# A change to a kernel

A Trainium2 kernel in Tile. Each change is traced through the code before it is run; then its result is given, and at the end why.

## The inputs

From the reference program:

~~~python
D_MODEL = 1024
BATCH = 1
SEQ = 512
DEPTH = 2
CHUNK = 64
D_RWKV = D_MODEL // 2
HEAD_SIZE = 64
N_HEADS = D_RWKV // HEAD_SIZE
D_DECAY_LORA = max(32, int(round(1.8 * D_MODEL ** 0.5 / 32)) * 32)
D_AAA_LORA = max(32, int(round(1.8 * D_MODEL ** 0.5 / 32)) * 32)
D_MV_LORA = max(32, int(round(0.7 * D_MODEL ** 0.5 / 32)) * 32)
D_GATE_LORA = max(32, int(round(0.6 * D_MODEL ** 0.8 / 32)) * 32)
D_POOL = D_MODEL // 2
POOL_WINDOWS = (2, 4, 8, 16)
N_POOL_GROUPS = len(POOL_WINDOWS)
POOL_GROUP = D_POOL // N_POOL_GROUPS
D_FF = ((8 * D_MODEL // 3 + 255) // 256) * 256
N_SHIFT = 3 * D_RWKV + D_DECAY_LORA + D_AAA_LORA + D_GATE_LORA
N_IN = N_SHIFT + D_POOL + 2 * D_MODEL
N_MOD = 6 * D_MODEL
EPS_RMS = 1e-6
EPS_GN = 64e-5
kernel_name = "hybrid_rwkv7_multipool_adaln_trunk"
_drawn_inputs = setup_inputs
def setup_inputs(seed: int = 0) -> dict:
    key = jax.random.key(seed)
    ks = iter(jax.random.split(key, 32))
    f32 = jnp.float32
    def nrm(shape, s):
        return jax.random.normal(next(ks), shape, f32) * s
    def uni(shape, lo, hi):
        return jax.random.uniform(next(ks), shape, f32, lo, hi)
    L, Lv = DEPTH, DEPTH - 1
    return {
        "x": nrm((BATCH, SEQ, D_MODEL), 1.0),
        "c": nrm((BATCH, D_MODEL), 1.0),
        "ada_w": nrm((L, D_MODEL, N_MOD), 0.5 * D_MODEL ** -0.5),
        "ada_b": nrm((L, N_MOD), 0.1),
        "norm1_g": 1.0 + nrm((L, D_MODEL), 0.1),
        "w_in": nrm((L, D_MODEL, N_IN), D_MODEL ** -0.5),
        "v_down": nrm((Lv, D_MODEL, D_MV_LORA), D_MODEL ** -0.5),
        "mu_shift": uni((L, N_SHIFT), 0.0, 1.0),
        "mu_v": uni((Lv, D_MV_LORA), 0.0, 1.0),
        "w0": uni((L, D_RWKV), -6.0, -1.0),
        "w_up": nrm((L, D_DECAY_LORA, D_RWKV), 0.5 * D_DECAY_LORA ** -0.5),
        "a0": nrm((L, D_RWKV), 0.1),
        "a_up": nrm((L, D_AAA_LORA, D_RWKV), 0.5 * D_AAA_LORA ** -0.5),
        "v0": nrm((Lv, D_RWKV), 0.1),
        "v_up": nrm((Lv, D_MV_LORA, D_RWKV), 0.5 * D_MV_LORA ** -0.5),
        "g_up": nrm((L, D_GATE_LORA, D_RWKV), D_GATE_LORA ** -0.5),
        "k_k": 0.85 + nrm((L, D_RWKV), 0.05),
        "k_a": 1.0 + nrm((L, D_RWKV), 0.05),
        "r_k": nrm((L, N_HEADS, HEAD_SIZE), 0.1),
        "lnx_g": 1.0 + nrm((L, D_RWKV), 0.1),
        "lnx_b": nrm((L, D_RWKV), 0.02),
        "pool_w": nrm((L, N_POOL_GROUPS, POOL_GROUP, POOL_GROUP), POOL_GROUP ** -0.5),
        "pool_scale": 1.0 + nrm((L, D_POOL), 0.1),
        "proj_a": nrm((L, D_RWKV, D_MODEL), D_RWKV ** -0.5),
        "proj_b": nrm((L, D_POOL, D_MODEL), D_POOL ** -0.5),
        "w_out": nrm((L, D_MODEL, D_MODEL), D_MODEL ** -0.5),
        "norm2_g": 1.0 + nrm((L, D_MODEL), 0.1),
        "w_gu": nrm((L, D_MODEL, 2 * D_FF), D_MODEL ** -0.5),
        "w_down": nrm((L, D_FF, D_MODEL), D_FF ** -0.5),
        "final_g": 1.0 + nrm((D_MODEL,), 0.1),
    }
def setup_inputs(seed=0):
    import zlib
    import numpy as np
    out = dict(_drawn_inputs(seed))
    spreads = {}
    factors = {'v_down': 2.925,
     'mu_v': 6.544,
     'w_up': 8.0,
     'a0': 8.0,
     'v0': 8.0,
     'v_up': 2.981,
     'k_k': 5.308,
     'k_a': 5.143,
     'lnx_g': 4.264,
     'lnx_b': 8.0}
    for name, (base, spread) in spreads.items():
        noise = np.random.default_rng([zlib.crc32(name.encode()), seed]).standard_normal(out[name].shape)
        drawn = base * np.exp(spread * noise) if base else spread * noise
        out[name] = __import__('jax').numpy.asarray(drawn.astype(out[name].dtype))
    for name, factor in factors.items():
        out[name] = (out[name] * factor).astype(out[name].dtype)
    return out
~~~

## The kernel

This version passes the check below. Parts that the changes do not touch are left out, as marked.

~~~python
import itertools
import math
from contextlib import ExitStack
import numpy as np
import concourse.bacc as bacc
import concourse.bass as bass
import concourse.tile as tile
from concourse import mybir
from concourse.bass_utils import run_bass_kernel_spmd
F32 = mybir.dt.float32
F32R = mybir.dt.float32r
AF = mybir.ActivationFunctionType
ALU = mybir.AluOpType
PSUM = bass.MemoryType.PSUM
DRAM = bass.MemoryType.DRAM
P = 128
D = 1024
S = 512
L = 2
KC = D // P
FF = 2816
FC = FF // P
NJ = 4
C = 64
NC_ = S // C
N_SHIFT = 1824
N_POOL = 512
WINDOWS = (2, 4, 8, 16)
PAD = 16
DECAY = math.exp(-0.5)
EPS_RMS = 1e-6
EPS_GN = 64e-5
O_R, O_K, O_V, O_WL, O_GL = 0, 512, 1024, 1536, 1664
LORA, GL, GV, POOL0, KRV0, GATE0 = 0, 1, 2, 3, 7, 19
N_CH = 35
COLS = {}
def _layout():
    at = 0
    for l in range(L):
        for name, n in (
            ("ada_b", 48), ("norm1_g", 8), ("mu", 15), ("w0", 4), ("a0", 4), ("v0", 4),
            ("k_k", 4), ("k_a", 4), ("r_k", 4), ("lnx_g", 4), ("lnx_b", 4),
            ("pool_scale", 4), ("norm2_g", 8),
        ):
            COLS[name, l] = at
            at += n
    COLS["final_g"] = at
    return at + 8
N_COLS = _layout()
PARS = [(0, slice(0, C), slice(C, P)), (1, slice(C, P), slice(0, C))]
SOME = (1, 1)
NORM = (16, 4)
EARLY = (5, 6, 4, 4)
HEAD = (2, 3, 0)
SLOT = (
# ... lines 56 to 58 left out
SOLVE = (51, 2)
CHAIN = (1, 2, 1, 1)
ALL = slice(0, S)
HALVES = (slice(0, S // 2), slice(S // 2, S))
CST = {"ident": (0, 128), "block": (128, 128), "mask": (256, 128), "reset": (384, 512), "count": (896, 64)}
N_CST = 960
def constants():
    cst = np.zeros((P, N_CST), np.float32)
    p = np.arange(P)
    cst[:, 0:128] = np.eye(P)
    cst[:, 128:256] = (p[:, None] // C) == (p[None, :] // C)
    s, t = (p % C)[:, None], np.arange(C)[None, :]
    cst[:, 256:320] = s < t
    cst[:, 320:384] = s <= t
    cst[:, 384:896] = (np.arange(S) % C != 0)[None, :]
    for g, w in enumerate(WINDOWS):
        cst[:, 896 + 16 * g : 912 + 16 * g] = (1.0 / np.minimum(np.arange(1, 17), w))[None, :]
    return cst
class Trunk:
    def __init__(self, ctx, tc, a, out):
        self.ctx, self.tc, self.nc, self.a, self.out = ctx, tc, tc.nc, a, out
        self.pinned, self.last = False, None
        nc = self.nc
        pool = lambda **k: ctx.enter_context(self.pool(**k))
        self.const = pool(name="const", bufs=1)
        self.wraw = pool(name="wraw", bufs=4)
        self.whl = pool(name="whl", bufs=2)
        self.hp = pool(name="hp", bufs=1)
        self.psum = pool(name="psum", bufs=4, space=PSUM)
        self.dram = pool(name="dram", bufs=1, space=DRAM)
        self.cst = self.const.tile([P, N_CST], F32, name="cst")
        self.cols = self.const.tile([P, N_COLS], F32, name="cols")
        self.ones = self.const.tile([P, P], F32, name="ones")
        self.blockr = self.const.tile([P, P], F32R, name="blockr")
        self.mean = self.const.tile([P, 1], F32, name="mean")
        self.eps = self.const.tile([P, 2], F32, name="eps")
        self.mods = [self.const.tile([P, 48], F32, name=f"mods{l}") for l in range(L)]
        self.gsc = [self.const.tile([P, 16], F32, name=f"gsc{l}") for l in range(L)]
        self.omka = [self.const.tile([P, 4], F32, name=f"omka{l}") for l in range(L)]
        self.xs = [self.dram.tile([P, S], F32, name=f"xs{k}") for k in range(KC)]
        self.vf = [self.dram.tile([P, S], F32, name=f"vf{j}") for j in range(NJ)]
    def pool(self, **k):
        if "space" in k:
            return self.tc.tile_pool(**k)
        return self.tc.tile_pool(reuse_waits="tile", **k)
    def c(self, name):
        at, n = CST[name]
        return self.cst[:, at : at + n]
    def col(self, key, i, rows=slice(0, P)):
        at = COLS[key] + i
        return self.cols[rows, at : at + 1]
    def acc(self):
        return self.psum.tile([P, S], F32, tag="acc", name="acc")
    def m(self):
        return self.psum.tile([P, S], F32, tag="m", name="m")
    def weights(self, src, engine=None, pool=None):
        nc = self.nc
        raw = self.wraw.tile([P, 1024], F32, tag="raw", name="raw")
        nc.sync.dma_start(raw, src)
        hi = (pool or self.whl).tile([P, 1024], F32R, tag="whi", name="whi")
        lo = (pool or self.whl).tile([P, 1024], F32R, tag="wlo", name="wlo")
        nc.scalar.copy(hi, raw)
        (engine or nc.vector).tensor_tensor(lo, raw, hi.bitcast(F32), ALU.subtract)
        return hi, lo
    def weights_in(self, l, i, engine=None, pool=None):
        if i != GV:
            return self.weights(self.a["w_in"][l, i], engine, pool)
        nc = self.nc
        raw = self.wraw.tile([P, 1024], F32, tag="raw", name="raw")
        nc.sync.dma_start(raw, self.a["w_in"][l, i])
        both = (pool or self.whl).tile([P, 1024], F32R, tag="whi", name="whi")
        cut = lambda t, at: t.rearrange("p (k n) -> p k n", n=P)[:, :, at : at + C]
        nc.scalar.copy(cut(both, 0), cut(raw, 0))
        (engine or nc.vector).tensor_tensor(cut(both, C), cut(raw, C), cut(both, 0).bitcast(F32), ALU.subtract)
        return both, None
    def mm(self, *args, transpose=False, **k):
        tensor = self.nc.tensor
        i = (tensor.transpose if transpose else tensor.matmul)(*args, **k).ins
        if self.pinned and self.last:
            order = mybir.DependencyInfo(mybir.DependencyClass.NoSync, mybir.DependencyReason.DATA)
            self.tc.add_manual_dep(i, self.last.name, order, reason="order")
        self.last = i
    def block(self, ps, w, i, hi, lo, start, stop):
        if w[1] is None:
            passes = [(ps, P, hi), (ps[0:C], C, lo)]
            for n, (o, m, x) in enumerate(passes if start else passes[::-1]):
                self.mm(o, w[0][:, i * P : i * P + m], x, start=start and n == 0, stop=stop and n == 1)
            return
        wh, wl = w[0][:, i * P : (i + 1) * P], w[1][:, i * P : (i + 1) * P]
        self.mm(ps, wh, hi, start=start, stop=False)
        self.mm(ps, wh, lo, start=False, stop=False)
        self.mm(ps, wl, hi, start=False, stop=stop)
    def split(self, hi, lo, x, engine=None):
        nc = self.nc
        nc.scalar.copy(hi, x)
        (engine or nc.vector).tensor_tensor(lo, x, hi.bitcast(F32), ALU.subtract)
    def rows(self, l, i, pool=None):
        raw = (pool or self.wraw).tile([P, 1024], F32, tag="raw", name="raw")
        self.nc.sync.dma_start(raw, self.a["ada"][l, i])
        return raw
    def modulation(self, l, which, raws=None):
        nc = self.nc
        b = COLS["ada_b", l]
        for i in which:
            raw = raws[i] if raws else self.rows(l, i)
            nc.vector.tensor_tensor_reduce(
                out=raw, in0=raw, in1=self.cact, scale=1.0, scalar=self.cols[:, b + i : b + i + 1],
                op0=ALU.mult, op1=ALU.add, accum_out=self.mods[l][:, i : i + 1],
            )
    def some(self, n):
        for _ in range(n):
            if self.todo:
                l, i = self.todo.pop(0)
                self.modulation(l, [i])
    def gains(self, l, which, lo=0, hi=KC):
        nc = self.nc
        g = COLS[("norm1_g", "norm2_g")[which], l]
        at = 24 * which + 8
        nc.vector.scalar_tensor_tensor(
            out=self.gsc[l][:, 8 * which + lo : 8 * which + hi], in0=self.mods[l][:, at + lo : at + hi],
            scalar=1.0, in1=self.cols[:, g + lo : g + hi], op0=ALU.add, op1=ALU.mult,
        )
    def start(self):
        nc, a = self.nc, self.a
        self.cact = self.const.tile([P, D], F32, name="cact")
        nc.sync.dma_start(self.cact, a["c"].partition_broadcast(P))
        nc.sync.dma_start(self.cols, a["cols"])
        nc.sync.dma_start(self.cst, a["cst"])
        nc.gpsimd.memset(self.ones, 1.0)
        nc.scalar.copy(self.blockr, self.c("block"))
        nc.gpsimd.memset(self.mean, 1.0 / D)
        nc.gpsimd.memset(self.eps[:, 0:1], EPS_RMS)
        nc.gpsimd.memset(self.eps[:, 1:2], EPS_GN)
        nc.scalar.activation(self.cact, self.cact, AF.Silu)
        self.sqrt_soon()
        for l in range(L):
            k = COLS["k_a", l]
            nc.gpsimd.tensor_scalar(
                self.omka[l], self.cols[:, k : k + 4], -1.0, 1.0, ALU.mult, ALU.add
            )
    def sqrt_soon(self):
        t = self.const.tile([P, 2], F32, tag="soon", name="soon")
        self.tc.keep_in_program_order(self.nc.scalar.activation(t, self.eps, AF.Sqrt))
    def square(self, x, k, hs):
        nc = self.nc
        if k == 0:
            self.ssum = self.tmp.tile([P, S], F32, tag="ssum", name="ssum", bufs=1)
            nc.scalar.activation(self.ssum[:, hs], x[:, hs], AF.Square)
        else:
            sq = self.tmp.tile([P, S], F32, tag="sq", name="sq", bufs=2)
            nc.scalar.activation(sq[:, hs], x[:, hs], AF.Square)
            nc.vector.tensor_tensor(self.ssum[:, hs], self.ssum[:, hs], sq[:, hs], ALU.add)
    def rstd(self, hs, between=lambda: None):
        nc = self.nc
        n = (hs.stop - hs.start) // P
        st = self.m()
        for w in range(n):
            at = hs.start + w * P
            self.mm(st[:, w : w + 1], self.ssum[:, at : at + P], self.mean, start=True, stop=True)
        r = self.tmp.tile([P, 4], F32, tag="r4", name="r4", bufs=2)
        nc.scalar.activation(r[:, 0:n], st[:, 0:n], AF.Sqrt, bias=self.eps[:, 0:1])
        nc.vector.reciprocal(r[:, 0:n], r[:, 0:n])
        dg = self.tmp.tile([P, S], F32, tag="sq", name="dg", bufs=2)
        for w in range(n):
            nc.vector.tensor_scalar(
                dg[:, w * P : (w + 1) * P], self.c("ident"), r[:, w : w + 1], None, ALU.mult
            )
        between()
        rb = st[:, 0 : n * P]
        self.mm(rb, self.ones, dg[:, 0 : n * P], start=True, stop=True)
        return rb
    def new_h(self):
        self.h = [
            (
                self.hp.tile([P, S], F32R, tag=f"hh{k}", name="hh"),
                self.hp.tile([P, S], F32R, tag=f"hl{k}", name="hl"),
            )
            for k in range(KC)
        ]
    def modulated(self, l, which, x, rb, k, hs):
        nc = self.nc
        n = hs.stop - hs.start
        t = self.tmp.tile([P, S], F32, tag="nt", name="nt", bufs=2)[:, 0:n]
        nc.vector.tensor_tensor(t, x[:, hs], rb, ALU.mult)
        h = self.tmp.tile([P, S], F32, tag="nh", name="nh", bufs=2)[:, 0:n]
        sh = self.mods[l][:, 24 * which + k : 24 * which + k + 1]
        g = self.gsc[l][:, 8 * which + k : 8 * which + k + 1]
        self.behind = nc.vector.tensor_scalar(h, t, g, sh, ALU.mult, ALU.add)
        hi, lo = self.h[k]
        nc.scalar.copy(hi[:, hs], h)
        (nc.gpsimd if k % 2 else nc.vector).tensor_tensor(lo[:, hs], h, hi[:, hs].bitcast(F32), ALU.subtract)
    def residual(self, m, ps, l, which, x, hs):
        nc = self.nc
        at = 16 + 24 * which + m
        nc.vector.scalar_tensor_tensor(
            out=x[:, hs], in0=ps[:, hs], scalar=self.mods[l][:, at : at + 1], in1=x[:, hs],
            op0=ALU.mult, op1=ALU.add,
        )
        self.square(x, m, hs)
    def stream(self, items, bank=None):
        ws = [self.weights(*items[0][0])] if items else []
        for i, (_, done) in enumerate(items):
            if i + 1 < len(items):
                ws.append(self.weights(*items[i + 1][0]))
            ps = (bank or self.acc)()
            for k in range(KC):
                self.block(ps, ws[i], k, *self.h[k], k == 0, k == KC - 1)
                if k == KC - 1:
                    done(ps)
                yield
    def go(self, stream, n=None):
        while n is None or n > 0:
            if next(stream, self) is self:
                return
            n = n and n - 1
    def outer(self, banks, ws, hs):
        for k in range(KC):
            hi, lo = self.h[k]
            for ps, w in zip(banks, ws):
                self.block(ps[:, hs], w, k, hi[:, hs], lo[:, hs], k == 0, k == KC - 1)
                yield
    def banked(self, ws):
        return [self.acc() if i < 4 else self.m() for i in range(len(ws))]
    def onward(self, l, which, xs, soon, late, last):
        self.new_h()
        a, b = HALVES
        self.go(last(a))
        ws, banks = soon(), None
        self.pinned = True
        under = last(b)
        for hs in HALVES:
            self.go(under, NORM[0])
            rb = self.rstd(hs, lambda: self.go(under, NORM[1]))
            for k in range(KC):
                self.modulated(l, which, xs[k], rb, k, hs)
            self.go(under)
            if banks is None:
                ws += late()
                banks = self.banked(ws)
            under = self.outer(banks, ws, hs)
        self.go(under)
        self.pinned = False
        return banks
    def shifted(self, l, ps, mu, dst):
        nc, pre = self.nc, self.pre
        z = pre.tile([P, S + 1], F32, tag="p", name="z")
        n = C if mu == GV else P
        z, dst = z[0:n], dst[0:n]
        nc.gpsimd.memset(z[:, 0:1], 0.0)
        nc.scalar.copy(z[:, 1:], ps[P - n :])
        if mu == GV:
            nc.vector.tensor_tensor(z[:, 1:], z[:, 1:], ps[0:n], ALU.add)
        nc.gpsimd.tensor_tensor(dst, z[:, 0:S], z[:, 1:], ALU.subtract)
        nc.vector.scalar_tensor_tensor(
            out=dst, in0=dst, scalar=self.col(("mu", l), mu, slice(0, n)), in1=z[:, 1:], op0=ALU.mult, op1=ALU.add
        )
    def loras(self, l, sm, sl):
        nc = self.nc
        sub = lambda out, x, hi: nc.vector.tensor_tensor(out, x, hi.bitcast(F32), ALU.subtract)
        raw = [self.wraw.tile([P, 1024], F32, tag="raw", name="raw") for _ in range(3)]
        nc.sync.dma_start(raw[0], self.a["wa_up"][l])
        nc.sync.dma_start(raw[1][0:96, :], self.a["gv_up"][l])
        nc.sync.dma_start(raw[2][:, 0:512], self.a["g_up"][l])
        self.wa = [sl.tile([P, n], F32R, name=f"wa{n}") for n in (1024, 512)]
        nc.scalar.copy(self.wa[0], raw[0])
        for par, h, o in PARS:
            cs = slice(par * 512, (par + 1) * 512)
            sub(self.wa[1][h], raw[0][h, cs], self.wa[0][h, cs])
        self.wgv = [p.tile([96, 512], F32R, name="wgv") for p in (sm, sl)[: l + 1]]
        for i in range(l + 1):
            cs = slice(512 * i, 512 * i + 512)
            nc.scalar.copy(self.wgv[i], raw[1][0:96, cs])
            sub(self.wgv[i][64:96], raw[1][64:96, cs], self.wgv[i][64:96])
        self.wg = [sm.tile([P, 512], F32R, name=f"wg{i}") for i in range(2)]
        self.split(*self.wg, raw[2][:, 0:512])
        self.xwa = [sl.tile([P, S], F32R, name=f"xwa{i}") for i in range(2)]
        self.xgv = [p.tile([96, S], F32R, name="xgv") for p in (sm, sl)[: l + 1]]
        self.xg = [sm.tile([P, S], F32R, name=f"xg{i}") for i in range(2)]
        x = self.pt("x")
        self.shifted(l, self.early.pop(LORA), LORA, x)
        nc.scalar.activation(x[0:C, :], x[0:C, :], AF.Tanh)
        for par, h, o in PARS:
            nc.scalar.copy(self.xwa[par][h], x[h])
            sub(self.xwa[par][o], x[h], self.xwa[par][h])
        x = self.pt("x")
        self.shifted(l, self.early.pop(GL), GL, x)
        nc.scalar.activation(x, x, AF.Sigmoid)
        self.split(*self.xg, x)
        x = self.pt("x")
        self.shifted(l, self.early.pop(GV), GV, x)
        nc.scalar.activation(x[0:32, :], x[0:32, :], AF.Sigmoid)
        q = [slice(32 * i, 32 * i + 32) for i in range(3)]
        for i in range(l + 1):
            nc.scalar.copy(self.xgv[i][q[i]], x[q[i]])
            sub(self.xgv[i][q[1 - i]], x[q[i]], self.xgv[i][q[i]])
            nc.scalar.copy(self.xgv[i][q[2]], x[q[i]])
    def gate(self, j, pool):
        nc = self.nc
        js = slice(j * P, (j + 1) * P)
        ps = self.m()
        self.mm(ps, self.wgv[0][:, js], self.xgv[0], start=True, stop=False)
        for w, x in ((0, 0), (0, 1), (1, 0)):
            self.mm(ps, self.wg[w][:, js], self.xg[x], start=False, stop=(w == 1))
        g = pool.tile([P, S], F32, tag="o", name="g", bufs=2)
        nc.scalar.copy(g, ps)
        nc.sync.dma_start(self.g[:, j, :], g)
    def up(self, i, js):
        nc = self.nc
        ps = self.m()
        h = PARS[i][1]
        self.mm(
            ps, self.wa[0][:, 512 * i + js.start : 512 * i + js.stop], self.xwa[i], start=True, stop=False
        )
        self.mm(ps, self.wa[1][h, js], self.xwa[i][h], start=False, stop=True)
        return ps
    def pt(self, name):
        return self.pre.tile([P, S], F32, tag="p", name=name)
    def pooled(self, l, zs, st, fill):
        nc, tc = self.nc, self.tc
        with self.pool(name="pl", bufs=1, side="right") as pl:
            pw = pl.tile([P, 512], F32, name="pw")
            nc.sync.dma_start(pw, self.a["pool_w"][l])
            yb = []
            for g in range(4):
                ps = zs[g]
                self.some(SOME[0])
                z = pl.tile([P, PAD + S], F32, tag="z", name="z", bufs=2)
                nc.gpsimd.memset(z[:, 0:PAD], 0.0)
                nc.scalar.copy(z[:, PAD:], ps)
                s, n = z, 1
                for i in range(g + 1):
                    q = pl.tile([P, PAD + S], F32, tag="q", name="q", bufs=2)
                    o = 2 * n - 1
                    eng = nc.gpsimd if i % 2 == 0 else nc.vector
                    eng.tensor_tensor(q[:, o:], s[:, o:], s[:, o - n : PAD + S - n], ALU.add)
                    s, n = q, 2 * n
                pd = pl.tile([P, S], F32, tag="pd", name="pd", bufs=2)
                nc.vector.scalar_tensor_tensor(
                    out=pd, in0=s[:, PAD:], scalar=1.0 / n, in1=z[:, PAD:], op0=ALU.mult, op1=ALU.subtract
                )
                hd = pl.tile([P, 16], F32, tag="hd", name="hd", bufs=2)
                nc.vector.tensor_tensor(
                    hd, s[:, PAD : PAD + 16], self.c("count")[:, 16 * g : 16 * g + 16], ALU.mult
                )
                nc.vector.tensor_tensor(pd[:, 0:16], hd, z[:, PAD : PAD + 16], ALU.subtract)
                self.go(st, KC)
                self.go(fill, EARLY[g])
                self.gate(g, pl)
                py = self.m()
                self.mm(py, pw[:, g * P : (g + 1) * P], pd, start=True, stop=True)
                sc = self.col(("pool_scale", l), g)
                hi = pl.tile([P, S], F32R, tag=f"yh{g}", name="yh")
                lo = pl.tile([P, S], F32R, tag=f"yl{g}", name="yl")
                nc.scalar.activation(hi, py, AF.Copy, scale=sc)
                nc.vector.scalar_tensor_tensor(
                    out=lo, in0=py, scalar=sc, in1=hi.bitcast(F32), op0=ALU.mult, op1=ALU.subtract
                )
                yb.append((hi, lo))
            self.pb = []
            for m in range(KC):
# ... lines 419 to 423 left out
                o = pl.tile([P, S], F32, tag="o", name="o", bufs=2)
                nc.scalar.copy(o, ps)
                d = self.dram.tile([P, S], F32, tag=f"pb{m}", name="pb")
                nc.sync.dma_start(d, o)
                self.pb.append(d)
                self.some(SOME[1])
    def sums(self, x):
        hi = self.pre.tile([P, S], F32R, tag="p", name="hi")
        self.nc.scalar.copy(hi, x)
        lo = self.pre.tile([P, S], F32R, tag="p", name="lo")
        self.nc.vector.tensor_tensor(lo, x, hi.bitcast(F32), ALU.subtract)
        ps = self.m()
        self.mm(ps, self.blockr, hi, start=True, stop=False)
        self.mm(ps, self.blockr, lo, start=False, stop=True)
        return ps
    def prepare(self, l, j):
        nc, pre = self.nc, self.pre
        js = slice(j * P, (j + 1) * P)
        sig = self.pt("sig")
        nc.scalar.activation(sig, self.up(0, js), AF.Sigmoid, bias=self.col(("w0", l), j))
        a = self.pt("a")
        nc.scalar.activation(a, self.up(1, js), AF.Sigmoid, bias=self.col(("a0", l), j))
        lc = self.pt("lc")
        nc.vector.tensor_tensor_scan(
            out=lc, data0=self.c("reset"), data1=sig, initial=0.0, op0=ALU.mult, op1=ALU.add
        )
        yield
        k = self.krv[j][0]
        n = self.pt("n")
        nc.scalar.activation(n, k, AF.Square, scale=self.col(("k_k", l), j))
        ps = self.sums(n)
        kk = self.pt("kk")
        nc.scalar.activation(kk, ps, AF.Sqrt)
        nc.vector.tensor_scalar(kk, kk, 1e-12, None, ALU.max)
        nc.vector.reciprocal(kk, kk)
        nc.vector.scalar_tensor_tensor(
            out=kk, in0=k, scalar=self.col(("k_k", l), j), in1=kk, op0=ALU.mult, op1=ALU.mult
        )
        t = self.pt("t")
        nc.vector.tensor_scalar(
            t, a, self.col(("k_a", l), j), self.omka[l][:, j : j + 1], ALU.mult, ALU.add
        )
        nc.vector.tensor_tensor(k, k, t, ALU.mult)
        nc.gpsimd.tensor_tensor(a, a, kk, ALU.mult)
        yield
        r = self.krv[j][1]
        pp = pre.tile([P, NC_, C + 1], F32, tag="p", name="pp")
        nc.gpsimd.memset(pp[:, :, 0:1], 1.0)
        nc.scalar.activation(pp[:, :, 1:], lc.rearrange("p (c t) -> p c t", t=C), AF.Exp, scale=-DECAY)
        pi = lc
        nc.scalar.activation(pi, lc, AF.Exp, scale=DECAY)
        nc.gpsimd.tensor_copy(self.pc[:, j, :], pp[:, :, C])
        rk = self.pt("rk")
        nc.vector.scalar_tensor_tensor(
            out=rk, in0=r, scalar=self.col(("r_k", l), j), in1=k, op0=ALU.mult, op1=ALU.mult
        )
        ct = lambda x: x.rearrange("p (c t) -> p c t", t=C)
        kr = self.kr[:, j, :, :]
        nc.gpsimd.tensor_tensor(kr[:, :, 0:C], ct(kk), pp[:, :, 0:C], ALU.mult)
        nc.gpsimd.tensor_tensor(kr[:, :, C:P], ct(r), pp[:, :, 1:], ALU.mult)
        bk = pre.tile([P, NC_, 2, C], F32, tag="bk", name="bk", bufs=2)
        for par, h, o in PARS:
# ... lines 486 to 489 left out
        ps = self.sums(rk)
        if l == 0:
            nc.sync.dma_start(self.vf[j], v)
        else:
            pv = self.m()
            self.mm(pv, self.wgv[1][:, js], self.xgv[1], start=True, stop=True)
            sv = self.pt("sv")
            nc.scalar.activation(sv, pv, AF.Sigmoid, bias=self.col(("v0", l), j))
            d = self.pt("d")
            nc.sync.dma_start(d, self.vf[j])
            nc.gpsimd.tensor_tensor(d, d, v, ALU.subtract)
            nc.vector.tensor_tensor(d, d, sv, ALU.mult)
            nc.vector.tensor_tensor(v, v, d, ALU.add)
        bv = self.pt("bv")
        nc.vector.tensor_tensor(bv, ps, v, ALU.mult)
        nc.gpsimd.tensor_scalar(bv, bv, self.col(("lnx_b", l), j), None, ALU.add)
        for par, h, o in PARS:
            nc.sync.dma_start(self.bv[PARS[j % 2][1], 2 * (j // 2) + par, :], bv[h])
        yield
        mask = self.c("mask").unsqueeze(1).to_broadcast([P, 4, P])
        for c4 in range(0, NC_, 4):
            for par, h, o in PARS:
                ps = self.m()
                for i in range(4):
                    self.mm(
                        ps[:, i * P : (i + 1) * P], bk[h, c4 + i, :, :].rearrange("p a b -> p (a b)"),
                        self.kr[h, j, c4 + i, :], start=True, stop=True,
                    )
                nc.vector.tensor_tensor(
# ... lines 519 to 521 left out
        for par, h, o in PARS:
            ident = self.c("ident")[h, h]
            ps = self.m()
            for c in range(NC_):
                self.mm(
                    ps[:, c * C : (c + 1) * C], bk[h, c, :, :].rearrange("p a b -> p (a b)"), ident, transpose=True
                )
            nc.scalar.copy(self.bt[:, j, par, :, :].rearrange("p c t -> p (c t)"), ps)
            ps = self.m()
            for c in range(NC_):
                w = c * C - (1 - par) * C
                if 0 <= w <= S - P:
                    self.mm(ps[:, c * C : (c + 1) * C], v[h, w : w + P], ident, transpose=True)
                else:
                    self.mm(
                        ps[o, c * C : (c + 1) * C], v[h, c * C : (c + 1) * C], ident, start=True, stop=True
                    )
            nc.scalar.copy(self.vt[o, j, :, par, :], ps[o, :].rearrange("p (c t) -> p c t", t=C))
            yield
    def solve(self):
        nc, tc = self.nc, self.tc
        B = 32
        units = [(j, c) for j in range(NJ) for c in range(NC_)]
        with self.pool(name="sv", bufs=1, side="right") as sv:
            tmp = sv.tile([P, B, B], F32, name="tmp")
            A = sv.tile([P, B, B], F32, name="A")
            T = sv.tile([P, B, B], F32, name="T")
            tn = sv.tile([P, B, B], F32, name="tn")
            y1 = A
            nc.gpsimd.memset(T, 0.0)
            nc.gpsimd.memset(T.rearrange("p a b -> p (a b)")[:, 0 : B * B : B + 1], 1.0)
            quads = [
                (q // 2, slice(q * B, (q + 1) * B), slice((q % 2) * B, (q % 2 + 1) * B)) for q in range(4)
            ]
            for par, rows, t in quads:
                if t.start:
                    nc.gpsimd.memset(self.tt[rows, :, 0:B], 0.0)
                nc.vector.transpose(
                    A[rows].rearrange("p t (j c) -> p t j c", j=NJ),
                    self.ar[rows, :, par, :, t].rearrange("p j c t -> p t j c"),
                )
            for s in range(B - 1):
# ... lines 564 to 570 left out
                nc.vector.tensor_tensor(
                    T[:, s + 1 :, 0 : s + 1], T[:, s + 1 :, 0 : s + 1], tmp[:, 0:n, 0 : s + 1], ALU.subtract
                )
            yield
# ... lines 575 to 579 left out
            for par, rows, t in reversed(quads):
                nc.vector.transpose(self.tt[rows, :, t].rearrange("p u t -> p t u"), T[rows])
            below = [(slice(q * C, q * C + B), slice(q * C + B, (q + 1) * C)) for q in range(2)]
            us = lambda g: slice(16 * g, 16 * g + 16)
            for g in range(2):
                ps = self.m()
# ... lines 586 to 613 left out
    def chain(self, l, sc):
# ... lines 615 to 620 left out
        for c in range(NC_):
# ... lines 622 to 628 left out
            zs = sc.tile([P, NJ * C], F32, tag="zs", name="zs", bufs=1)
# ... lines 630 to 641 left out
            if c < NC_ - 1:
# ... lines 643 to 647 left out
                hn = sc.tile([P, NJ, C], F32, tag="hn", name="hn", bufs=2)
# ... lines 649 to 678 left out
    def read(self, l, sc, c, y):
        nc = self.nc
        ts = slice(c * C, (c + 2) * C)
        b = sc.tile([P, NJ, 2 * C], F32, tag="b", name="b", bufs=2)
        nc.sync.dma_start(b, self.bv[:, :, ts])
        g = sc.tile([P, NJ, 2 * C], F32, tag="g", name="g", bufs=2)
        nc.sync.dma_start(g, self.g[:, :, ts])
        n = 2 * NJ
        st = sc.tile([P, n, 6], F32, tag="st", name="st", bufs=2)
        mv = sc.tile([P, n, 2], F32, tag="mv", name="mv", bufs=2)
# ... lines 689 to 696 left out
        yn = sc.tile([P, n, C], F32, tag="yn", name="yn", bufs=1)
# ... lines 698 to 721 left out
    def mixer(self, l):
# ... lines 723 to 725 left out
        self.pre = right.enter_context(self.pool(name="pre", bufs=13, side="right"))
# ... lines 727 to 733 left out
        self.g = self.dram.tile([P, NJ, S], F32, tag="g", name="gd")
        self.krv = {}
        def krv(j, i):
            def done(ps):
                if i == 0:
                    self.krv[j] = []
                t = self.pt("krv"[i])
                self.shifted(l, ps, 3 + 3 * j + i, t)
                self.krv[j].append(t)
            return (self.a["w_in"][l, KRV0 + 3 * j + i],), done
# ... lines 744 to 749 left out
        with ExitStack() as ctx:
            ga = ctx.enter_context(self.pool(name="ga", bufs=2))
            def gated(i, m):
                def done(ps):
                    g = ga.tile([P, S], F32, tag="g", name="g")
                    nc.scalar.activation(g, ps, AF.Sigmoid)
                    d = self.dram.tile([P, S], F32, tag=f"g{i}{m}", name="gd")
                    nc.sync.dma_start(d, g)
                    gate[i, m] = d
                return (self.a["w_in"][l, GATE0 + 8 * i + m], nc.gpsimd), done
            gates = self.stream([gated(i, m) for i in range(2) for m in range(KC)])
            rw = ctx.enter_context(self.pool(name="rw", bufs=1))
            self.kr = rw.tile([P, NJ, NC_, P], F32, name="kr")
            self.ar = rw.tile([P, NJ, 2, NC_, P], F32, name="ar")
            self.bt = rw.tile([P, NJ, 2, NC_, C], F32, name="bt")
            self.vt = rw.tile([P, NJ, NC_, 2, C], F32, name="vt")
            self.pc = rw.tile([P, NJ, NC_], F32, name="pc")
            self.bv = self.dram.tile([P, NJ, S], F32, tag="bv", name="bvd")
# ... lines 768 to 771 left out
            for j in range(NJ):
                last = j == NJ - 1
                for n, ahead, some in SLOT:
                    self.go(gates if last else st, (n + 1) // 2 if last else n)
                    if some:
                        self.some(1)
# ... lines 778 to 781 left out
            right.close()
            gp = ctx.enter_context(self.pool(name="gp", bufs=1))
            self.tt = gp.tile([P, NJ * NC_, C], F32, name="tt")
            solve = self.solve()
            next(solve)
            self.go(gates, SOLVE[0])
            self.pinned = True
            for _ in solve:
                self.go(gates, SOLVE[1])
            yap = right.enter_context(self.pool(name="ya", bufs=1, side="right"))
            self.ya = [yap.tile([P, NJ, S], F32R, name=n) for n in ("yah", "yal")]
            with self.pool(name="ch", bufs=1) as sc:
                for step in self.chain(l, sc):
                    self.go(gates, CHAIN[step])
# ... lines 796 to 803 left out
        with ExitStack() as ctx:
            mx = ctx.enter_context(self.pool(name="mx", bufs=1))
            mixed = []
            with self.pool(name="mg", bufs=3) as mg:
                for m in range(KC):
# ... lines 809 to 813 left out
                    g0, g1, pb = (mg.tile([P, S], F32, tag=n, name=n) for n in ("g0", "g1", "pb"))
                    nc.sync.dma_start(g0, gate[0, m])
                    nc.sync.dma_start(g1, gate[1, m])
                    nc.sync.dma_start(pb, self.pb[m])
                    nc.gpsimd.tensor_tensor(g1, g1, pb, ALU.mult)
                    nc.vector.tensor_tensor(g0, ps, g0, ALU.mult)
                    nc.vector.tensor_tensor(g0, g0, g1, ALU.add)
                    hi = mx.tile([P, S], F32R, name=f"mh{m}")
                    lo = mx.tile([P, S], F32R, name=f"ml{m}")
# ... lines 823 to 825 left out
            self.sqrt_soon()
            wo = ctx.enter_context(self.pool(name="wo", bufs=3))
            wk = ctx.enter_context(self.pool(name="wk", bufs=4))
            def product(m, w, hs):
                ps = self.acc() if hs.start == 0 else self.m()
                for k in range(KC):
                    hi, lo = mixed[k]
                    self.block(ps[:, hs], w, k, hi[:, hs], lo[:, hs], k == 0, k == KC - 1)
                    if k == KC - 1:
                        self.residual(m, ps, l, 0, self.x[m], hs)
                    yield
            for m in range(KC):
                x = self.xp.tile([P, S], F32, tag=f"x{m}", name="x")
                nc.sync.dma_start(x, self.a["x"][m] if l == 0 else self.xs[m])
                self.x.append(x)
            wout = lambda m, pool=None: self.weights(self.a["w_out"][l, m], None, pool)
# ... lines 842 to 844 left out
            self.banks = self.onward(
                l, 1, self.x,
                lambda: [self.weights(self.a["w_gu"][l, i], nc.gpsimd if i % 2 else None, wk) for i in range(4)],
                lambda: [],
                lambda hs: itertools.chain(*(product(5 + i, w[i], hs) for i in range(3))),
            )
    def mlp(self, l):
        nc, tc = self.nc, self.tc
        right, left = ExitStack(), ExitStack()
        mr = right.enter_context(self.pool(name="mr", bufs=1, side="right"))
        ml = left.enter_context(self.pool(name="ml", bufs=1))
        hid = []
        for m in range(FC):
            ps = []
            for i in range(2 * m, 2 * m + 2):
                if i < len(self.banks):
                    ps.append(self.banks[i])
                else:
                    w = self.weights(self.a["w_gu"][l, i], nc.gpsimd if i % 2 == 1 else None)
                    ps.append(self.acc())
                    for k in range(KC):
                        self.block(ps[-1], w, k, *self.h[k], k == 0, k == KC - 1)
                    with tc.issue_after(self.behind.ins):
                        self.some(1)
            s = mr.tile([P, S], F32, tag="s", name="s", bufs=2)
            nc.scalar.activation(s, ps[0], AF.Silu)
            nc.vector.tensor_tensor(s, s, ps[1], ALU.mult)
            pool = ml if m < 8 else mr
            hi = pool.tile([P, S], F32R, name=f"fh{m}")
            lo = pool.tile([P, S], F32R, name=f"fl{m}")
# ... lines 875 to 881 left out
        def product(m, hs):
            ps = self.acc() if hs.start == 0 else self.m()
            for k in range(FC):
                n = m * FC + k
                if n // 8 not in ws:
                    ws[n // 8] = self.weights(
                        self.a["w_down"][l, n // 8], None, t3 if n // 8 == FC - 1 else None
                    )
                hi, lo = hid[k]
# ... lines 891 to 899 left out
        if l < L - 1:
            self.gains(l + 1, 1)
            def weights(i, pool=None):
                return self.weights_in(l + 1, i, nc.gpsimd if i % 2 else None, pool)
            def late():
                right.close()
                left.close()
                wk = self.left.enter_context(self.pool(name="wk", bufs=2))
                return [weights(i, wk) for i in range(2, 4)]
            banks = self.onward(l + 1, 0, self.x, lambda: [weights(i) for i in range(2)], late, lambda hs: product(KC - 1, hs))
            self.early = dict(enumerate(banks))
        else:
            self.go(product(KC - 1, HALVES[0]))
            under = product(KC - 1, HALVES[1])
            self.pinned = True
            for hs in HALVES:
                self.go(under, NORM[0])
                rb = self.rstd(hs, lambda: self.go(under, NORM[1]))
                for k in range(KC):
                    at = COLS["final_g"] + k
                    x = self.x[k][:, hs]
                    nc.vector.scalar_tensor_tensor(
                        out=x, in0=x, scalar=self.cols[:, at : at + 1], in1=rb, op0=ALU.mult, op1=ALU.mult
                    )
                    nc.sync.dma_start(self.out[k][:, hs], x)
# ... lines 925 to 927 left out
    def run(self):
        nc, tc = self.nc, self.tc
        with self.pool(name="t1", bufs=1) as self.tmp, self.pool(name="w0", bufs=7) as w0:
            xin = []
            for k in range(KC):
                x = w0.tile([P, S], F32, name=f"xi{k}", bufs=1)
                nc.sync.dma_start(x, self.a["x"][k])
                xin.append(x)
            self.start()
            for k in range(KC):
                self.square(xin[k], k, ALL)
            ws, raws = [], {}
            for k in range(KC):
                raws[KC + k] = self.rows(0, KC + k, w0)
                raws[k] = self.rows(0, k, w0)
                if k < KRV0:
                    ws.append(self.weights_in(0, k, nc.gpsimd, w0))
            self.new_h()
            rb = self.rstd(ALL)
            for k in range(KC):
                self.modulation(0, (KC + k, k), raws)
                self.gains(0, 0, k, k + 1)
                self.modulated(0, 0, xin[k], rb, k, ALL)
            banks = self.banked(ws)
            self.go(self.outer(banks, ws, ALL))
            self.early = dict(enumerate(banks))
        self.todo = [(0, i) for i in range(16, 48)]
        for l in range(L):
            self.x = []
            with ExitStack() as self.left:
                self.mixer(l)
                if l < L - 1:
                    self.todo += [(l + 1, i) for i in range(48)]
                self.mlp(l)
def lay_out(i):
# ... lines 963 to 968 left out
    def blocks(w, kc):
        l, k, n = w.shape
        w = w.reshape(l, kc, P, n // P, P).transpose(0, 3, 2, 1, 4)
        return w
# ... lines 973 to 975 left out
    win = np.zeros((L, D, N_CH * P), f)
    mu = np.zeros((L, 15, P), f)
    idx = [(LORA, order[0]), (GL, order[1]), (GV, tail)]
    for g in range(4):
        idx.append((POOL0 + g, np.arange(N_SHIFT + g * P, N_SHIFT + (g + 1) * P)))
# ... lines 981 to 983 left out
    for g in range(16):
        at = N_SHIFT + N_POOL + g * P
        idx.append((GATE0 + g, np.arange(at, at + P)))
    for ch, cols in idx:
        win[:, :, ch * P : ch * P + len(cols)] = i["w_in"][:, :, cols]
        if cols[0] < N_SHIFT:
            m = ch if ch < POOL0 else ch - KRV0 + 3
            mu[:, m, : len(cols)] = i["mu_shift"][:, cols]
    win[1:, :, GV * P + 32 : GV * P + 64] = i["v_down"]
    mu[1:, GV, 32:64] = i["mu_v"]
    win[:, :, GV * P + C : (GV + 1) * P] = win[:, :, GV * P : GV * P + C]
    a["w_in"] = con(blocks(win, KC).reshape(L, N_CH, P, D))
    for n in ("proj_a", "proj_b"):
        a[n] = con(
            blocks(i[n][:, swap] if n == "proj_a" else i[n], 4).reshape(L, 4, 2, P, 4, P).transpose(0, 1, 3, 2, 4, 5).reshape(L, 4, P, D)
        )
    a["w_out"] = con(blocks(i["w_out"], KC).reshape(L, KC, P, D))
    gu = i["w_gu"].reshape(L, D, 2, FC, P).transpose(0, 1, 3, 2, 4).reshape(L, D, 2 * FF)
    a["w_gu"] = con(blocks(gu, KC).reshape(L, 2 * FC, P, D))
    wd = blocks(i["w_down"], FC)
    wd = wd.transpose(0, 1, 3, 2, 4).reshape(L, FC, 8, P, P).transpose(0, 1, 3, 2, 4)
    a["w_down"] = con(wd.reshape(L, FC, P, D))
    wa = np.concatenate([i["w_up"], i["a_up"]], axis=2)
    a["wa_up"] = con(np.concatenate([wa, wa], axis=1))
    a["g_up"] = con(i["g_up"][:, :P, swap])
    gv = np.zeros((L, 3, 32, 1024), f)
    gv[..., :512] = i["g_up"][:, None, P:, swap]
    gv[1:, ..., 512:] = i["v_up"][:, None]
    a["gv_up"] = gv.reshape(L, 96, 1024)
    a["pool_w"] = con(i["pool_w"].transpose(0, 2, 1, 3).reshape(L, P, 512))
    cols = np.zeros((P, N_COLS), f)
    def put(key, v):
        v = v.reshape(-1, P).T
        cols[:, COLS[key] : COLS[key] + v.shape[1]] = v
    for l in range(L):
        for n in ("ada_b", "norm1_g", "w0", "a0", "k_k", "k_a", "r_k", "lnx_g", "lnx_b", "pool_scale", "norm2_g"):
            put((n, l), i[n][l].reshape(-1)[swap] if n == "lnx_g" else i[n][l])
        put(("mu", l), mu[l])
        if l:
            put(("v0", l), i["v0"][l - 1])
    put("final_g", i["final_g"])
    a["cols"] = cols
    return a
def build(nc, arrays):
    aps = {
        n: nc.dram_tensor(f"in_{n}", v.shape, F32, kind="ExternalInput").ap() for n, v in arrays.items()
    }
    out = nc.dram_tensor("out_y", (KC, P, S), F32, kind="ExternalOutput").ap()
    with tile.TileContext(nc) as tc, ExitStack() as ctx:
        Trunk(ctx, tc, aps, out).run()
def kernel(**inputs):
    nc = bacc.Bacc("TRN2", target_bir_lowering=False, num_devices=1)
    arrays = lay_out(inputs)
    build(nc, arrays)
    r = run_bass_kernel_spmd(nc, [{f"in_{n}": v for n, v in arrays.items()}], core_ids=[0])
    y = r.results[0]["out_y"]
    return np.ascontiguousarray(y.reshape(D, S).T).reshape(1, S, D)
~~~

## The check

Each version is built for the chip and then run in the instruction-level simulator with its race detector on. The run must end, and the outputs must be finite and agree with the reference within bounds. A version can fail by a data race, a semaphore race, a deadlock, NaN or inf, wrong values, a read of memory that it has not written, or a refusal by the build. The simulator fills memory that was never written with NaN and refuses most reads of bytes that still belong to an earlier tile. Tile gives a tile its slot at its first write; tiles of one tag take their slots in the order in which the code first writes them, while other ready work may be reordered; a deadlock over slots is found when the kernel is built.

## Change 1, to the kernel above

~~~diff
--- before.py
+++ after.py
@@ -1029,7 +1029,7 @@
         n: nc.dram_tensor(f"in_{n}", v.shape, F32, kind="ExternalInput").ap() for n, v in arrays.items()
     }
     out = nc.dram_tensor("out_y", (KC, P, S), F32, kind="ExternalOutput").ap()
-    with tile.TileContext(nc) as tc, ExitStack() as ctx:
+    with tile.TileContext(nc, linearize=True) as tc, ExitStack() as ctx:
         Trunk(ctx, tc, aps, out).run()
 def kernel(**inputs):
     nc = bacc.Bacc("TRN2", target_bir_lowering=False, num_devices=1)
~~~

### Trace

1. The diff has one hunk, in `build`. `tile.TileContext(nc)` becomes `tile.TileContext(nc, linearize=True)`. No buffer, bank, tag, shape, index or operand changes. What changes is how the traced instructions are ordered: the name asks for the order of the code in place of the priority heap's order. The Trainium skill does not say what the argument does. The steps below take it as program order, and step 7 returns to that reading.

2. Values first. Program order keeps every write-then-read order that the code has, so no operand changes and no arithmetic differs. `self.start()` writes `cols`, `cst`, `ones` and `eps` before their readers in the code. `mm` with `self.pinned` adds edges from an earlier traced matmul to a later one, which agree with program order. `issue_after(self.behind.ins)` also points from an earlier instruction to later ones. None of these makes a cycle with program order.

3. Slots are the other matter. A tile takes a slot at its first write, and a slot is free only after every accessor of its former tile. Under the heap, a blocked first write lets ready later work pass. In program order it does not. Question: does any code write the (bufs+1)th tile of a tag before the last reader of the first?

4. `run` is the first place.
   - The pool is `self.pool(name="w0", bufs=7) as w0`.
   - The loop `for k in range(KC)` calls `raws[KC + k] = self.rows(0, KC + k, w0)` and `raws[k] = self.rows(0, k, w0)`.
   - `rows` does `(pool or self.wraw).tile([P, 1024], F32, tag="raw", name="raw")` and then `nc.sync.dma_start(raw, ...)`, the first write.
   - Each `rows` call takes a slot of tag `raw` in `w0`, and the tile has no own `bufs`, so there are seven slots.

   By hand:
   - k=0 writes raws[8] and raws[0], slots 1 and 2.
   - k=1 writes raws[9] and raws[1], slots 3 and 4.
   - k=2 writes raws[10] and raws[2], slots 5 and 6.
   - k=3 writes raws[11], slot 7, then raws[3], the eighth tile.
   - k=7 would bring the count to sixteen.

5. Who frees a slot? The `raws` are read only by `self.modulation(0, (KC + k, k), raws)`, in `tensor_tensor_reduce(out=raw, in0=raw, ...)`. That stands in the next loop, after `self.new_h()` and `self.rstd(ALL)`. Could `weights_in` in the first loop free one? Its raw comes from `self.wraw.tile`, another pool, and its `both`/`hi`/`lo` use tags `whi` and `wlo` in `w0`: at most seven for `k < KRV0`, which fit. The `xi{k}` tiles have their own tags with `bufs=1`. Nothing between the eighth DMA and the second loop reads a `w0` raw. So the DMA of raws[3] waits for the reduce on raws[8], and in program order that reduce stands behind the DMA. This is a cycle. Under the heap the reduces for raws[8] and raws[0] pass the blocked DMA, which is how the original order gets through.

6. Remaining places, briefly.
   - `wraw` has four slots; `weights`, `weights_in` and `modulation` without `raws` read each raw right after its DMA, and `loras` writes three before it reads them, so it closes.
   - `stream` holds `ws[i]` and `ws[i+1]` in the two slots of `whl`, and one stream alone closes at `ws.append`, which follows the last block of `ws[i-1]`.
   - In `mlp` for l=0, `onward` runs `self.go(last(a))`, then `soon()`, then `last(b)`. `soon()` calls `weights(i)` for two blocks with `pool=None`, hence `whl`. `product(KC - 1, ...)` covers n=154..175, so it reads `ws[19]`, `ws[20]` and `ws[21]`; only 21 is in `t3`. The b half would reread 19 and 20 after `soon()` asks for their slots: a second cycle of the same kind, unless left-out lines of `product` alter `ws`.
   - `pooled` interleaves `st` and `fill`; how `fill` is made is left out, so nothing is claimed there.

7. On the reading of the argument: if it only chained instructions after the heap had ordered them, the order found today would survive and merely be serial. The name and the code do not settle this, so some chance of a pass remains. With program order the eighth `rows` DMA cannot be placed, on any timing.

8. Forecast: no fault of value, bank or operand was found. The first fault met is the slot cycle in `run`, with sixteen `raw` tiles written into seven slots before the first reader; it rests on printed lines only and would be found when the kernel is built. The `soon()` cycle in `mlp` comes later. A deadlock is the expected outcome.

Verdict before the run: it deadlocks (chance of passing: 8 in 100).

### Result

The version deadlocked.

~~~text
DeadlockException: Deadlock detected!
Tile raw_186 (needed by I-187, InstDMACopy from kernel.py::157) is waiting for a slot of tag 'raw' (without tag= or offset=, a tile's tag is its name) of pool 'w0' (bufs=7); all of that tag's slots are held by raw_155, raw_157, raw_165, raw_167, raw_175, raw_177, raw_184.
If the tiles on a line above must be live at the same time, raise bufs= for their tag or give some of them another tag.
  line 1037, in kernel: build(nc, arrays)
  line 1032, in build: with tile.TileContext(nc, linearize=True) as tc, ExitStack() as ctx:
~~~

## Trying a fix

Step 5 found this: `raw_186`, the eighth `rows` tile of `w0`, waits on seven held slots. The loads must stand beside their `modulation`. Step 6's likely `whl` cycle is mended too: `soon` loads nothing, and `late` takes those slots after `last(b)`.

~~~diff
--- before.py
+++ after.py
@@ -906,6 +906,6 @@
                 left.close()
                 wk = self.left.enter_context(self.pool(name="wk", bufs=2))
-                return [weights(i, wk) for i in range(2, 4)]
-            banks = self.onward(l + 1, 0, self.x, lambda: [weights(i) for i in range(2)], late, lambda hs: product(KC - 1, hs))
+                return [weights(i) for i in range(2)] + [weights(i, wk) for i in range(2, 4)]
+            banks = self.onward(l + 1, 0, self.x, lambda: [], late, lambda hs: product(KC - 1, hs))
             self.early = dict(enumerate(banks))
         else:
@@ -939,6 +939,4 @@
             ws, raws = [], {}
             for k in range(KC):
-                raws[KC + k] = self.rows(0, KC + k, w0)
-                raws[k] = self.rows(0, k, w0)
                 if k < KRV0:
                     ws.append(self.weights_in(0, k, nc.gpsimd, w0))
@@ -946,4 +944,6 @@
             rb = self.rstd(ALL)
             for k in range(KC):
+                raws[KC + k] = self.rows(0, KC + k, w0)
+                raws[k] = self.rows(0, k, w0)
                 self.modulation(0, (KC + k, k), raws)
                 self.gains(0, 0, k, k + 1)
~~~

Each pair of `raw` tiles is now read before the next pair is written, so seven slots suffice in program order. In `mlp` both halves of the last product are traced before `whl` is asked for again. No pool grows and no value changes. The risk lies in left-out lines: the interleaved streams of `mixer` share `whl`, and `prepare` shares the thirteen `p` slots, so a further cycle may have been hidden. Chance of passing: 52 in 100.

The patched version deadlocked.

~~~text
DeadlockException: Deadlock detected!
Tile whi_786 (needed by I-788, InstTensorCopy from kernel.py::120) is waiting for a slot of tag 'whi' (without tag= or offset=, a tile's tag is its name) of pool 'whl' (bufs=2); all of that tag's slots are held by whi_655, whi_756.
If the tiles on a line above must be live at the same time, raise bufs= for their tag or give some of them another tag.
  line 1037, in kernel: build(nc, arrays)
  line 1032, in build: with tile.TileContext(nc, linearize=True) as tc, ExitStack() as ctx:
~~~

### A second try, on top of the first

The first fault is gone; another that it hid now shows. The scalar copy in `weights` wants a third `whi` slot of `whl`, while `whi_655` and `whi_756` hold both. Counting tiles and instructions puts those at steps 9 and 17 of the stream `fill`, most likely `krv`, which `pooled` advances by `EARLY`, 5 + 6 + 4 + 4 = 19 steps. Step 19 stops inside the third item, with the fourth loaded. `whi_786` then follows the last `yb.append`, so it is likely the `proj_b` load in the left-out lines. The remaining readers of the two tiles stand behind it, and `linearize=True` lets none pass. At `l == 1`, `st` and `fill` likely collide too. The 19 steps must follow the `pb` loop; a second pool would cost 16 KiB where `rw` leaves little.

~~~diff
--- before.py
+++ after.py
@@ -403,5 +403,4 @@
                 nc.vector.tensor_tensor(pd[:, 0:16], hd, z[:, PAD : PAD + 16], ALU.subtract)
                 self.go(st, KC)
-                self.go(fill, EARLY[g])
                 self.gate(g, pl)
                 py = self.m()
@@ -428,4 +427,5 @@
                 self.pb.append(d)
                 self.some(SOME[1])
+            self.go(fill, sum(EARLY))
     def sums(self, x):
         hi = self.pre.tile([P, S], F32R, tag="p", name="hi")
~~~

While `st` and the `pb` loop use `whl`, `fill` now holds nothing in it, and it still leaves `pooled` 19 steps on, so later counts in `SLOT` stay as they were. No memory is added and no value changes. What remains open is in left-out lines: the thirteen `p` slots shared by `krv` and `prepare`, the start of `gates` beside the end of `krv`, and the weights of the output products may each hide a further cycle. Chance of passing: 54 in 100.

The patched version passed the check.

The pass confirms that the three moves together leave no slot cycle under program order; the patched version was not run on a chip. The patch cures the fault for the check and keeps `linearize=True`. It gives up `fill` steps between the pool groups and loads issued ahead in `run` and `mlp`. `krv`, `proj_b` and the clash at `l == 1` were guesses at left-out lines. The `mlp` hunk, never tested alone, is not proven needed.

## Why change 1 failed

The rule comes from the check's own text: a tile takes its slot at its first write, so in program order a first write that finds all of its tag's slots taken can be placed only if every use of one of the tiles that hold them stands before it. That the argument keeps program order is inferred from its name and from these results.

The same loops stand in the passing kernel. There, ready reduces may be ordered ahead of the waiting DMA, and that protected them.

The second run adds a rule for generators: `stream` loads `ws[i + 1]` before the blocks of `ws[i]`, so inside any item but the last it holds both slots of `whl`. Another `weights` call traced there can be placed only if the stream's later matmuls may pass it.

On a chip. The build stops while the instructions are being ordered, so no program exists and nothing reaches a chip.

The trace in hindsight. Steps 4 and 5 decided it, and they hold. Step 7's doubt, that the argument might only chain an order the heap had already made, is settled against that reading, because an order existed for the same loops without the argument. Step 6 declined to judge `pooled`; the second message came from a stream left inside an item there, and moving the `fill` steps behind the `pb` loop removed it. Step 6's cycle at `soon()` in `mlp` rests on left-out lines of `product`. It was never seen in a message: the first build stopped before it, and both patched versions had already moved those loads.

To carry over. When a change makes Tile keep program order, count for each tag, at each first write, the tiles already written whose last use is still to come, against `bufs`: here sixteen `raw` tiles met seven slots, which only reordering had allowed. Count also what a paused generator such as `stream` still holds.
